# A change to a kernel

A Trainium2 kernel in Tile. Each change is traced through the code before it is run; then its result is given, and at the end why.

## The inputs

From the reference program:

~~~python
D_MODEL = 1024
BATCH = 1
SEQ = 1024
DEPTH = 2
GRID_W = 64
CTX_LEN = 256
N_ATT_HEADS = 4
ATT_HEAD_DIM = 64
ATT_V_DIM = 2 * ATT_HEAD_DIM
QK_WIDTH = N_ATT_HEADS * 2 * ATT_HEAD_DIM
ATT_WIDTH = N_ATT_HEADS * ATT_V_DIM
CONV_WIDTH = D_MODEL // 4
CONV_WIDTH_K = 3
FOURIER_WIDTH = D_MODEL // 4
FOURIER_GROUPS = 4
FOURIER_GROUP_DIM = FOURIER_WIDTH // FOURIER_GROUPS
MIX_WIDTH = ATT_WIDTH + CONV_WIDTH + FOURIER_WIDTH
IN_WIDTH = 2 * QK_WIDTH + ATT_WIDTH + 3 * CONV_WIDTH + FOURIER_WIDTH
SPLITS = (QK_WIDTH, 2 * QK_WIDTH, 2 * QK_WIDTH + ATT_WIDTH,
          2 * QK_WIDTH + ATT_WIDTH + CONV_WIDTH,
          2 * QK_WIDTH + ATT_WIDTH + 2 * CONV_WIDTH,
          2 * QK_WIDTH + ATT_WIDTH + 3 * CONV_WIDTH)
D_FF = 4 * D_MODEL
Q_BLOCK = 128
ROPE_BASE = 10000.0
LN_EPS = 1e-5
RMS_EPS = 1e-5
DEEPNORM_ALPHA = (2 * DEPTH) ** 0.25
DEEPNORM_BETA = (8 * DEPTH) ** -0.25
kernel_name = "hymba_diffattn_conv_fnet_deepnorm_trunk"
def setup_inputs(seed: int = 0) -> dict:
    key = jax.random.key(seed)
    ks = jax.random.split(key, 20)
    f32 = jnp.float32
    D = D_MODEL
    x = jax.random.normal(ks[0], (BATCH, SEQ, D), f32)
    c = jax.random.normal(ks[1], (BATCH, D), f32)
    ctx = jax.random.normal(ks[2], (BATCH, CTX_LEN, D), f32)
    c_ctx = jax.random.normal(ks[3], (D,), f32)
    w_mod = jax.random.normal(ks[4], (DEPTH, D, 6 * D), f32) * D ** -0.5
    b_mod = jax.random.normal(ks[5], (DEPTH, 6 * D), f32) * 0.02
    col_scale = jnp.ones((IN_WIDTH,), f32).at[2 * QK_WIDTH:2 * QK_WIDTH + ATT_WIDTH].set(DEEPNORM_BETA)
    w_in = jax.random.normal(ks[6], (DEPTH, D, IN_WIDTH), f32) * D ** -0.5 * col_scale
    diff_lambda = jax.random.normal(ks[7], (DEPTH, 4, ATT_HEAD_DIM), f32) * 0.1
    subln_w = 1.0 + 0.02 * jax.random.normal(ks[8], (DEPTH, ATT_V_DIM), f32)
    conv_w = jax.random.normal(ks[9], (DEPTH, CONV_WIDTH_K, CONV_WIDTH), f32) * CONV_WIDTH_K ** -0.5
    conv_b = jax.random.normal(ks[10], (DEPTH, CONV_WIDTH), f32) * 0.02
    w_out = jax.random.normal(ks[11], (DEPTH, MIX_WIDTH, D), f32) * MIX_WIDTH ** -0.5 * DEEPNORM_BETA
    ln1_g = 1.0 + 0.02 * jax.random.normal(ks[12], (DEPTH, D), f32)
    ln1_b = 0.02 * jax.random.normal(ks[13], (DEPTH, D), f32)
    w_up = jax.random.normal(ks[14], (DEPTH, D, D_FF), f32) * D ** -0.5 * DEEPNORM_BETA
    w_down = jax.random.normal(ks[15], (DEPTH, D_FF, D), f32) * D_FF ** -0.5 * DEEPNORM_BETA
    ln2_g = 1.0 + 0.02 * jax.random.normal(ks[16], (DEPTH, D), f32)
    ln2_b = 0.02 * jax.random.normal(ks[17], (DEPTH, D), f32)
    return {"x": x, "c": c, "ctx": ctx, "c_ctx": c_ctx, "w_mod": w_mod, "b_mod": b_mod,
            "w_in": w_in, "diff_lambda": diff_lambda, "subln_w": subln_w, "conv_w": conv_w,
            "conv_b": conv_b, "w_out": w_out, "ln1_g": ln1_g, "ln1_b": ln1_b, "w_up": w_up,
            "w_down": w_down, "ln2_g": ln2_g, "ln2_b": ln2_b}
def setup_inputs(seed=0):
    import zlib
    import numpy as np
    out = dict(_drawn_inputs(seed))
    spreads = {}
    factors = {'b_mod': 2.808, 'diff_lambda': 3.539, 'subln_w': 8.0, 'conv_b': 8.0}
    for name, (base, spread) in spreads.items():
        noise = np.random.default_rng([zlib.crc32(name.encode()), seed]).standard_normal(out[name].shape)
        drawn = base * np.exp(spread * noise) if base else spread * noise
        out[name] = __import__('jax').numpy.asarray(drawn.astype(out[name].dtype))
    for name, factor in factors.items():
        out[name] = (out[name] * factor).astype(out[name].dtype)
    return out
~~~

## The kernel

This version passes the check below. Parts that the changes do not touch are left out, as marked.

~~~python
import math
import numpy as np
import concourse.bacc as bacc
import concourse.bass as bass
import concourse.tile as tile
from concourse import mybir
from concourse.bass_utils import run_bass_kernel_spmd
F32 = mybir.dt.float32
F32R = mybir.dt.float32r
AF = mybir.ActivationFunctionType
ALU = mybir.AluOpType
AX = mybir.AxisListType
# ... lines 13 to 15 left out
SEQ = 1024
CTX = 256
TOK = SEQ + CTX
DEPTH = 2
NH = 4
FF = 4096
KT = D // 128
NFF = FF // 128
ALPHA = (2 * DEPTH) ** 0.25
# ... lines 25 to 30 left out
ORDER = ["k0 u0 u1 F k2 q0 c0 g0 k1 v0 c1 q1 q2 g1 q3 k3 v1", "k0 q0 v0 F u0 c0 g0 k1 q1 u1 c1 g1 k2 q2 k3 q3 v1"]
WQ = 2
BG = 4
DB = (1, 4, 5, 6, 7, 8)
UO = (0, 1, 1, 2, 3, 4, 4, 5)
UE = (0, 0, 1, 2, 3, 3, 4, 5)
RY = 1
PRE = 4
BGD = 1
PREK = 5
BGS = 3
FT = 0
# ... lines 43 to 48 stand in the diff
WOE = 1
WO = ((0, 0), (0, 1), (2, 0), (2, 1), (4, 0), (4, 1), (6, 0), (6, 1))
MANA = None
LAG = 3
HLOAD = (4, 1)
VLOAD = (2, 0)
SLICES = (3, 5, 8)
SQ = 'scalar'
def host_layout(a):
# ... lines 58 to 61 left out
    o["xT"] = xa.T.reshape(KT, 128, TOK)
# ... lines 63 to 80 left out
    o["lnr"] = ln
    o["lnc"] = ln.reshape(2, 4, KT, 128).transpose(3, 0, 1, 2)
    o["sub"] = a["subln_w"].T
    o["dl"] = a["diff_lambda"].reshape(1, 512)
    return {k: np.ascontiguousarray(v) for k, v in o.items()}
def const_arrays():
# ... lines 87 to 91 left out
    t = np.arange(SEQ)
# ... lines 93 to 112 left out
def chunks(n):
    out = []
    c = 0
    while c < n:
        out.append((c, min(512, n - c)))
        c += 512
    return out
class Prog:
    def __init__(self, nc, tc, a, out, pools):
        self.nc, self.tc, self.a, self.out = nc, tc, a, out
        self.cp, self.sp, self.pp, self.dp = pools
# ... lines 124 to 131 left out
    def nm(self, s):
        self.n += 1
        return f"{s}_{self.n}"
    def s5(self, dt=F32, shape=(128, 1280)):
        return self.sp.tile(list(shape), dt, tag="s5", bufs=self.N5, name=self.nm("a"))
    def s4(self, dt=F32, shape=(128, 1024)):
        return self.sp.tile(list(shape), dt, tag="s4", bufs=self.N4, name=self.nm("b"))
# ... lines 139 to 144 left out
    def p3(self):
        t = self.pp.tile([128, 3, 512], F32, tag="p3", bufs=2, name=self.nm("p"))
        return t.rearrange("p a b -> p (a b)")
    def p1(self):
        return self.pp.tile([128, 512], F32, tag="p1", bufs=2, name=self.nm("q"))
# ... lines 150 to 152 left out
    def load(self, dst, src):
        if dst.dtype == F32R:
            dst = dst.bitcast(F32)
        self.last_load = self.nc.sync.dma_start(dst, src).ins
# ... lines 157 to 160 left out
    def lo(self, out, x, hi, eng=None):
        (eng or self.nc.vector).tensor_tensor(out, x, hi, op=ALU.subtract)
    def mm3(self, out, lh, ll, rh, rl, start, stop):
        mm = self.nc.tensor.matmul
        mm(out, lh, rh, start=start, stop=False)
        mm(out, lh, rl, start=False, stop=False)
        mm(out, ll, rh, start=False, stop=stop)
    def wq_push(self, src, shape, los=None):
        self.wsrc.append((src, shape, los))
    def wq_fill(self, depth, eng=None):
        while self.wsrc and len(self.wrdy) < depth:
            src, shape, los = self.wsrc.pop(0)
            self.wrdy.append(self.wblock(src, shape, eng, los))
    def wget(self):
        self.wq_fill(1)
        return self.wrdy.pop(0)
    def run_bg(self, n):
        while n > 0 and self.bg:
            try:
                n -= next(self.bg[0])
            except StopIteration:
                self.bg.pop(0)
    def flush_bg(self):
        while self.bg:
            self.run_bg(1)
        while self.modtail:
            self.tailq.append(self.modtail.pop(0))
        self.flush_tails()
    def setup(self):
        nc = self.nc
        c = self.s4(F32, [128, KT, 2])
        self.load(c, self.a["cT"])
# ... lines 193 to 198 left out
        nc.vector.tensor_scalar(self.sT, self.sT, 1.0, None, op0=ALU.add)
# ... lines 200 to 207 left out
        self.grow = {}
# ... lines 209 to 232 left out
    def mod_jobs(self, idx):
# ... lines 234 to 237 left out
        def job(q, kt):
            cs = slice(256 * q, 256 * q + 256)
            def load():
                w = self.sp.tile([128, 2, 256], F32, tag="mw", bufs=2, name=self.nm("w"))
                with self.tc.issue_after(self.anchor):
                    self.load(w, self.a["wmr"][idx, :, kt:kt + 2, cs])
                return w
# ... lines 245 to 268 left out
        for load, run in self.mod_jobs(idx):
# ... lines 270 to 279 left out
        for i, (_, run) in enumerate(jobs):
# ... lines 281 to 288 left out
        ps = self.tailp()
# ... lines 290 to 310 left out
    def fold(self, l, which, lc, ch, vecs):
        nc = self.nc
        A = self.sm([128, 2, KT], bufs=4, tag="fold")
        B = self.sm([128, 2, KT], bufs=4, tag="fold")
        for v in vecs:
            nc.vector.tensor_tensor(A[:, v], self.lnc[:, lc, which], self.modc[:, l, ch + 1, v], op=ALU.mult)
            nc.vector.tensor_tensor(B[:, v], self.lnc[:, lc, which + 1], self.modc[:, l, ch + 1, v], op=ALU.mult)
            nc.vector.tensor_tensor(B[:, v], B[:, v], self.modc[:, l, ch, v], op=ALU.add)
        return A, B
    def first_xmod(self):
        nc = self.nc
        X, raw, wm, pm, rs = [], {}, {}, {}, {}
# ... lines 323 to 345 left out
        def fold(k):
            pt = self.p1()
            for i in range(2):
                nc.tensor.matmul(pt[:, 2 * i:2 * i + 2], rs[k][:, 128 * i:128 * i + 128], self.fold4,
                                 start=True, stop=True)
            for i in range(2):
                nc.vector.tensor_scalar(self.modc[:, 0, i, :, k], pt[:, 2 * i:2 * i + 2],
                                        self.bmc[:, 0, i, k:k + 1], float(i), op0=ALU.add, op1=ALU.add)
            x = raw.pop(k)[2]
            for v, sl in ((0, slice(0, SEQ)), (1, slice(SEQ, TOK))):
                nc.vector.tensor_scalar(x[:, sl], x[:, sl], self.modc[:, 0, 1, v, k:k + 1],
                                        self.modc[:, 0, 0, v, k:k + 1], op0=ALU.mult, op1=ALU.add)
            hi = self.s5(F32R)
            lo = self.s5(F32R)
            nc.scalar.copy(hi, x)
            h = TOK if k < KT - 1 else 640
            self.lo(lo[:, :h], x[:, :h], hi[:, :h], nc.gpsimd)
            if h < TOK:
                self.lo(lo[:, h:], x[:, h:], hi[:, h:])
            X.append((hi, lo))
        def part(kt, b):
# ... lines 367 to 374 left out
        ps = [self.p3(), self.p3()]
        self.wq_push(self.a["wi"][0, FB0], [128, KT, 128])
        self.wq_push(self.a["wi"][0, FB0 + 1], [128, KT, 128])
        W = []
        for i in range(KT + 2):
# ... lines 380 to 382 left out
            if i == 1:
                W = [self.wget(), self.wget()]
# ... lines 385 to 395 left out
        hi = self.s4(F32R, shape)
        lo = (los or self.s4)(F32R, shape)
# ... lines 398 to 400 left out
    def proj(self, X, n, bg=0):
        wh, wl = self.wget()
        self.wq_fill(self.WQ)
        ps = self.p3()
# ... lines 405 to 412 left out
    def pre(self, X, groups, per, ahead=0):
        ws = [self.wget() for _ in range(2)]
        self.wq_fill(ahead)
        ps = [None, None]
        for g in groups:
            if g is None:
                yield True
                continue
            c, w = g
            for i in range(2):
                if ps[i] is None:
                    ps[i] = self.p3()
                for kt in range(KT):
                    xh, xl = X[kt]
                    self.mm3(ps[i][:, c:c + w], ws[i][0][:, kt], ws[i][1][:, kt], xh[:, c:c + w], xl[:, c:c + w],
                             kt == 0, kt == KT - 1)
                    if kt % per == per - 1:
                        yield False
        self.ready = ps
# ... lines 432 to 443 left out
        hi = self.s5(F32R)
        lo = self.s5(F32R)
# ... lines 446 to 452 left out
    def vproj(self, X, l, pair):
# ... lines 454 to 456 left out
        for t in range(TOK // 128):
            ps = self.p1()
            sl = slice(128 * t, 128 * t + 128)
# ... lines 460 to 471 left out
    def mt_store(self, kt, hi, lo, n):
        g, i = self.MTG[kt]
        self.store(self.MT[g][0][i, :, :n], hi[:, :n])
        self.store(self.MT[g][1][i, :, :n], lo[:, :n])
    def mix_out(self, x, kt, n):
        hi = self.s5(F32R)
        lo = self.s5(F32R)
# ... lines 479 to 483 left out
        ps = self.proj(X, n)
# ... lines 485 to 488 left out
        ps = self.proj(X, n)
# ... lines 490 to 501 left out
        ps = self.proj(X, n)
# ... lines 503 to 543 left out
    def fourier2(self, n):
# ... lines 545 to 565 left out
        for b in range(2):
            hi, lo = comps[b]
            po = self.p3()
            for r0 in range(0, nr, 2):
# ... lines 570 to 578 left out
                for i in range(2):
                    sl = slice(128 * (r0 + i), 128 * (r0 + i) + 128)
# ... lines 581 to 593 left out
    def in_proj(self, X, l, PS=None):
        if MANA:
            with self.tc.manual_schedule(engines=MANA):
                self.in_proj_units(X, l, PS)
        else:
            self.in_proj_units(X, l, PS)
# ... lines 600 to 612 left out
    def in_proj_units(self, X, l, PS):
# ... lines 614 to 618 left out
        self.MT = [[self.dr([c, 128, TOK]) for _ in range(2)] for c in (4, 3, 1)]
# ... lines 620 to 625 left out
        st = {}
        for u in units:
# ... lines 628 to 641 left out
            elif u == "v0":
                for _ in self.vproj(X, l, 0):
                    pass
            elif u[0] == "u":
                st["z", b] = self.conv_u(X, n)
            elif u[0] == "c":
                st["y", b] = self.conv_gc(X, l, b, n, st["z", b])
            elif u[0] == "g":
                self.conv_gb(X, b, n, st["y", b])
# ... lines 651 to 653 left out
    def v_load(self, h):
        v = self.s4(F32, [128, 8, 128]), self.s4(F32, [128, 2, 128])
        c = slice(128 * (h % 2), 128 * (h % 2) + 128)
        self.load(v[0], self.Vd[h // 2][:, :8, c])
        self.load(v[1], self.Vd[h // 2][:, 8:, c])
        return v
    def head_load(self, h, l):
        n = TOK if l == 0 else SEQ
# ... lines 662 to 664 left out
        for p in range(2):
            r = slice(64 * p, 64 * p + 64)
            q = self.s5(F32R)
            self.load(q[0:64, :n], qh[r, :n])
            self.load(q[64:128, :n], ql[r, :n])
            k = self.s5(F32R), self.s5(F32R)
            for i in range(2):
                self.load(k[0][64 * i:64 * i + 64], kh[r])
                self.load(k[1][64 * i:64 * i + 64], kl[r])
            Q.append(q)
            K.append(k)
        return Q, K
    def att_S(self, h, qb, keys, p):
        nc = self.nc
        Q, K = self.heads[h]
        k0 = 128 * keys[0]
        nkey = 128 * len(keys)
        qs = slice(128 * qb, 128 * qb + 128)
        ps = self.p3()
        for c, w in chunks(nkey):
            ks = slice(k0 + c, k0 + c + w)
# ... lines 686 to 690 left out
    def att_C(self, l, h, b, sums):
        nc = self.nc
        Q, K = self.heads[h]
        qs = slice(SEQ + 128 * b, SEQ + 128 * b + 128)
        ks = slice(SEQ, TOK)
        ps = self.p3()
# ... lines 697 to 702 left out
        e = self.s4(F32, [128, 512])
# ... lines 704 to 708 left out
    def att_mixc(self, l, e, S):
# ... lines 710 to 713 left out
        nc.vector.scalar_tensor_tensor(e[:, :256], e[:, 256:512], cf, e[:, :256], op0=ALU.mult, op1=ALU.add)
    def att_X(self, ps, mx, nkey, s):
        e = self.s5()
        self.nc.scalar.activation(e[:, :nkey], ps[:, :nkey], AF.Exp, bias=mx, accum_out=s)
        return e
    def att_mix(self, l, nkey, E, S, w):
# ... lines 720 to 723 left out
        if w:
            nc.vector.scalar_tensor_tensor(E[0][:, :w], E[1][:, :w], cf, E[0][:, :w], op0=ALU.mult, op1=ALU.add)
        if nkey > w:
            r = slice(w, nkey)
            nc.gpsimd.tensor_scalar(E[1][:, r], E[1][:, r], cf, 0.0, op0=ALU.mult, op1=ALU.add)
            nc.gpsimd.tensor_tensor(E[0][:, r], E[1][:, r], E[0][:, r], op=ALU.add)
    def att_T(self, E, Ec, aT, b, g):
        nc = self.nc
        pt = self.p1().rearrange("p (a q) -> p a q", q=128)
        src = [E[0][:, c:c + 128] for c in range(512 * g, min(512 * g + 512, TOK), 128)]
# ... lines 734 to 736 left out
        for i, e in enumerate(src):
# ... lines 738 to 744 left out
    def att_AV(self, h, qb, ctx, aT, oT):
# ... lines 746 to 758 left out
        else:
            nc.vector.tensor_copy(oT[:, 128 * qb:128 * qb + 256], po[:, :256])
            if ctx:
                nc.vector.tensor_copy(oT[:, SEQ:TOK], po[:, 256:512])
    def att_stat(self, n, oT, sums, m, split=False):
        nc = self.nc
        nb = n // 128
        sq = self.s5()
# ... lines 767 to 776 left out
        ps = self.p1()
# ... lines 778 to 783 left out
        nc.vector.scalar_tensor_tensor(ms, pv, 1.0 / 128, ms, op0=ALU.mult, op1=ALU.add)
        nc.gpsimd.tensor_tensor(ms, ms, self.mhalf[:, :nb], op=ALU.pow)
        yield
    def att_fin(self, l, h, oT, sums, m):
        nc = self.nc
        n = TOK if l == 0 else SEQ
# ... lines 790 to 795 left out
        yield
        dm = self.dr([10, 128])
        self.store(dm[0:nb], mr[0:nb])
        mb = self.s5()
        self.load(mb[:, :n], dm.rearrange("a b -> (a b)")[None, :n].to_broadcast([128, n]))
        yield
        nc.gpsimd.tensor_tensor(oT[:, :n], oT[:, :n], mb[:, :n], op=ALU.mult)
        yield
# ... lines 804 to 809 stand in the diff
                                       op0=ALU.mult, op1=ALU.subtract)
        yield
        self.mt_store(h, hi, lo, n)
    def att_last(self, l, oT, sums, m):
# ... lines 814 to 820 stand in the diff
                t = c // 128 + i
                nc.tensor.transpose(pt[:, 128 * i:128 * i + 128], m[:, t:t + 1].to_broadcast([128, 128]),
                                    self.ident)
            cs = slice(c, c + w)
            nc.vector.scalar_tensor_tensor(oT[:, cs], oT[:, cs], self.sub[:, l:l + 1], pt[:, :w],
                                           op0=ALU.mult, op1=ALU.mult)
            nc.scalar.copy(hi[:, cs], oT[:, cs])
            self.lo(lo[:, cs], oT[:, cs], hi[:, cs])
# ... lines 829 to 835 stand in the diff
            for j in range(4):
                for b in range(2):
                    jobs.append((h, 2 * j, b, l == 0 and j == CT[h]))
        st = {}
        tails = []
        self.vh = {}
        def run_tails():
            for f in list(tails):
                try:
                    next(f)
                except StopIteration:
                    tails.remove(f)
        def v1(k):
            for _ in range(k):
                try:
                    next(self.v1)
                except StopIteration:
                    pass
        N = len(jobs)
        avq = []
        def av():
# ... lines 857 to 862 stand in the diff
            k = i - LAG
            if 0 <= k < N:
                kh, kqb, kb, kc = jobs[k]
                if kb == 0:
                    st["aT", kh, kqb] = [self.s4(F32, [128, 4, 256]) for _ in range(3)]
                E, Ec = st[k][0], st[k][2]
                T = [self.att_T(E, Ec and Ec[0], st["aT", kh, kqb], kb, g) for g in range(3)]
            def t(g):
                if g < len(T):
                    next(T[g])
            def c(g):
                if g < len(T):
                    next(T[g], None)
            if i < N:
                h, qb, b, ctx = jobs[i]
                if qb == 0 and b == 0:
                    st["h", h] = (self.s5(), self.sm([128, 10], bufs=3, tag="sums"),
                                  self.sm([128, 10], bufs=3, tag="mrow"))
# ... lines 881 to 886 stand in the diff
                v1(V1[1 + 2 * i])
            t(0)
            av()
            c(0)
            if i < N:
                e0 = self.att_X(*a0, TOK, S[0])
            if 0 < i <= N:
                j = st[i - 1]
                self.att_mix(l, TOK, j[0], j[1], MIXD if i < N - 1 else MIXE)
                if j[2]:
                    self.att_mixc(l, *j[2])
            if i < N:
# ... lines 899 to 906 stand in the diff
                e1 = self.att_X(*a1, TOK, S[1])
# ... lines 908 to 914 stand in the diff
                if h + 1 < NH:
                    if (qb, b) == HLOAD:
                        self.heads[h + 1] = self.head_load(h + 1, l)
                    if (qb, b) == VLOAD:
                        self.vh[h + 1] = self.v_load(h + 1)
                if h == NH - 1 and (qb, b) in WO:
                    self.wq_fill(1 + len(self.wrdy), WOE and self.nc.gpsimd)
            if 0 <= k < N:
                st.pop(k)
                if kb == 1:
                    avq.append(self.att_AV(kh, kqb, kc, st.pop(("aT", kh, kqb)), st["h", kh][0]))
                elif kh and kqb == 2:
# ... lines 927 to 938 stand in the diff
        for i in range(2):
            nc.vector.bn_stats(st[:, i], y[:, 512 * i:512 * i + 512])
        mv = self.sm([128, 2], bufs=4, tag="mv")
        nc.vector.bn_aggr(mv, st)
        r = self.sm([128, 1], bufs=12)
        nc.vector.tensor_scalar(r, mv[:, 1:2], LN_EPS, None, op0=ALU.add)
        nc.gpsimd.tensor_tensor(r, r, self.mhalf[:, 0:1], op=ALU.pow)
        m = self.sm([128, 1], bufs=12)
        nc.vector.scalar_tensor_tensor(m, mv[:, 0:1], -1.0, r, op0=ALU.mult, op1=ALU.mult)
        return r, m, mv[:, 0:1]
    def layernorm(self, y):
        r, m, _ = self.stats(y)
        self.nc.scalar.activation(y, y, AF.Identity, bias=m, scale=r)
    def bcast(self, ap):
        t = self.s4()
        self.load(t, ap.to_broadcast([128, D]))
        return t
    def to_T(self, ys, A, B, v, X, t0):
        nc = self.nc
        w = 128 * len(ys)
        for kp in range(KT // 2):
            pt = self.p1()
            tmp = self.s4(F32, [128, 512])
            for k in range(2):
                kt = 2 * kp + k
                for i, y in enumerate(ys):
                    nc.tensor.transpose(pt[:, w * k + 128 * i:w * k + 128 * i + 128],
                                        y[:, 128 * kt:128 * kt + 128], self.ident)
            for k in range(2):
                kt = 2 * kp + k
                hi, lo = X[kt]
                sl = slice(t0, t0 + w)
                pk = pt[:, w * k:w * k + w]
                tk = tmp[:, w * k:w * k + w]
                nc.scalar.activation(hi[:, sl], pk, AF.Identity, bias=B[:, v, kt:kt + 1],
                                     scale=A[:, v, kt:kt + 1])
                if k:
                    nc.vector.tensor_scalar(tk, pk, A[:, v, kt:kt + 1], B[:, v, kt:kt + 1],
                                            op0=ALU.mult, op1=ALU.add)
                else:
                    nc.scalar.activation(tk, pk, AF.Identity, bias=B[:, v, kt:kt + 1],
# ... lines 980 to 1092 stand in the diff
        G = {}
        def job(q, t):
            cs = slice(512 * q, 512 * q + 512)
            def load():
                if q not in G:
                    G[q] = [[self.sp.tile([128, 256], F32, tag="ma", bufs=4, name=self.nm("m")) for _ in range(2)]
                            for _ in range(2)]
                    for i in range(2):
                        c = slice(512 * q + 256 * i, 512 * q + 256 * i + 256)
                        for j in range(2):
                            self.load(G[q][j][i], self.a["lnr"][l, j:j + 1, c].to_broadcast([128, 256]))
                w = self.sp.tile([128, 2, 256], F32, tag="mw", bufs=2, name=self.nm("w"))
                self.load(w.rearrange("p a b -> p (a b)"), self.yn[t][:, cs])
                return w
            def run(w):
                for i in range(2):
                    nc.vector.tensor_tensor(w[:, i], w[:, i], G[q][0][i], op=ALU.mult)
                    nc.vector.tensor_tensor(w[:, i], w[:, i], G[q][1][i], op=ALU.add)
# ... lines 1111 to 1114 left out
            return load, run
        return [job(q, t) for q in range(2) for t in range(T)]
    def mlp_seq(self, l):
        seq = [("u", 0), ("u", 1), ("u", 2)]
        J = NFF // 2
        for j in range(J - 1 - l):
            seq.append(("d", j))
            seq += [("u", f) for f in (2 * j + 3, 2 * j + 4) if f < NFF]
        if l:
            seq.append(("u", NFF - 1))
        return seq
    def mlp_push(self, l):
        self.WQ = 2
        for k, i in self.mlp_seq(l):
            if k == "u":
                self.wq_push(self.a["wu"][l, i], [128, KT, 128])
            else:
                for e in range(2):
                    self.wq_push(self.a["wd"][l, 2 * i + e], [128, D])
    def mlp(self, X2, l):
        with self.tc.manual_schedule():
            self.mlp_steps(X2, l)
    def wload(self):
        if self.wsrc:
            src, shape, _ = self.wsrc.pop(0)
            raw = self.s4(F32, shape)
            self.load(raw, src)
            self.wraw.append(raw)
    def wconv(self, eng=None, late=False):
        if self.wraw:
            raw = self.wraw.pop(0)
            hi, lo = self.s4(F32R, raw.shape), self.s4(F32R, raw.shape)
            self.nc.scalar.copy(hi, raw)
            self.wlo = lambda: self.lo(lo, raw, hi, eng)
            if not late:
                self.wlo()
            self.wrdy.append((hi, lo))
    def mlp_steps(self, X2, l):
        nc = self.nc
        n = TOK if l == 0 else SEQ
        T = n // 128
        nd = NFF // 2 - 1 - l
        self.acc = []
        self.gs = {}
        self.wraw = []
# ... lines 1160 to 1162 left out
        jobs = self.resid_jobs(l, T)
# ... lines 1164 to 1167 left out
        tails = []
        def lo():
            if los:
                los.pop(0)()
        def evac(f, ps, split=False):
            r, hi, lw = self.s5(), self.s5(F32R), self.s5(F32R)
            H[f] = hi, lw
            for c, w in chunks(n) if split else [(0, n)]:
# ... lines 1176 to 1179 left out
                los.append(lambda s=s: self.lo(lw[:, s], r[:, s], hi[:, s]))
        def back(k=1):
            for _ in range(k):
                next(bg, None)
        def tail():
            while self.tailq:
                tails.append(self.tailq.pop(0))
            for f in list(tails):
                if next(f, 0) == 0:
                    tails.remove(f)
        def u(f, tasks, split=False):
            wh, wl = self.wrdy.pop(0)
            ps = self.p3()
            self.tailp = self.p1
            h = 0
            for c, w in chunks(n):
                for k0 in (0, 4):
                    for kt in range(k0, k0 + 4):
                        xh, xl = X2[kt]
                        self.mm3(ps[:, c:c + w], wh[:, kt], wl[:, kt], xh[:, c:c + w], xl[:, c:c + w],
# ... lines 1200 to 1205 left out
            while tails:
                tail()
            self.tailp = self.p3
# ... lines 1209 to 1212 left out
        def evac_part(f, ps, c, w):
            if f not in H:
                H[f] = self.s5(F32R), self.s5(F32R), self.s5()
# ... lines 1216 to 1220 left out
            los.append(lambda: self.lo(lw[:, s], r[:, s], hi[:, s]))
        def d(j, tasks, post=None):
            W = [self.wrdy.pop(0) for _ in range(2)]
            Hj = [H.pop(2 * j), H.pop(2 * j + 1)]
            for t in range(T):
                sl = slice(128 * t, 128 * t + 128)
                if j == 0:
                    self.acc.append(self.s4())
                for c in (0, 512):
                    ps = self.p1()
                    for i in range(2):
                        self.mm3(ps, Hj[i][0][:, sl], Hj[i][1][:, sl], W[i][0][:, c:c + 512], W[i][1][:, c:c + 512],
# ... lines 1233 to 1236 left out
                    else:
                        nc.vector.tensor_tensor(a, ps, a, op=ALU.add)
                if post:
                    post(t)
                for g in tasks.get(t, ()):
                    g()
            while tails:
                tail()
        xr = {}
        def rload(t):
            if t < T:
                xr[t] = self.s4()
                self.load(xr[t], self.X2d[t])
        def fold_res(t):
            if t < T:
# ... lines 1252 to 1273 left out
        ld, cv = self.wload, self.wconv
# ... lines 1275 to 1289 left out
        for j in range(nd):
            last = j == nd - 1
# ... lines 1292 to 1336 left out
    def finish_last(self, l, H, lo):
        nc = self.nc
        T = SEQ // 128
        lg = self.bcast(self.a["lnr"][l, 2:3])
        lb = self.bcast(self.a["lnr"][l, 3:4])
        W = self.lastW
        P = {}
        halves = (slice(0, 512), slice(512, 1024))
        def mm(t, c, r):
            sl = slice(128 * t, 128 * t + 128)
# ... lines 1347 to 1362 left out
        st, o = {}, {}
        for t in range(T):
# ... lines 1365 to 1370 left out
            for k, c in enumerate((0, 512)):
                mm(t, c, range(3, 4) if t == 0 else range(4))
                nc.vector.tensor_tensor(y[:, c:c + 512], P.pop((t, c)), y[:, c:c + 512], op=ALU.add)
# ... lines 1374 to 1378 left out
            if t == T - 1:
# ... lines 1380 to 1383 left out
            nc.vector.tensor_scalar(r, mv[:, 1:2], LN_EPS, None, op0=ALU.add)
            nc.gpsimd.tensor_tensor(r, r, self.mhalf[:, 0:1], op=ALU.pow)
            st[t] = r, mv
        x = self.s4()
        for c in halves:
            nc.vector.scalar_tensor_tensor(y[:, c], y[:, c], mv[:, 0:1], lg[:, c], op0=ALU.subtract, op1=ALU.mult)
        for c in halves:
            nc.vector.scalar_tensor_tensor(x[:, c], y[:, c], r, lb[:, c], op0=ALU.mult, op1=ALU.add)
            self.store(self.out[128 * t:128 * t + 128, c], x[:, c])
    def finish(self, l):
        with self.tc.manual_schedule():
            return self.finish_steps(l)
    def finish_steps(self, l):
        nc = self.nc
        T = TOK // 128
        A, B = self.fold(l + 1, 2, l, 0, (0, 1))
        W = {0: self.lastW, 1: []}
        X, F = [], []
        st, raws = {}, []
        self.xres = {}
        self.wraw = []
        def wraw(f):
            raw = self.s4()
            self.load(raw, self.a["wd"][l, f])
            raws.append(raw)
        def wmul(i):
            nc.gpsimd.tensor_tensor(raws[i], raws[i], self.gs[1], op=ALU.mult)
        def wconv():
            raw = raws.pop(0)
            hi, lo = self.s5(F32R, [128, D]), self.s5(F32R, [128, D])
            nc.scalar.copy(hi, raw)
            self.lo(lo, raw, hi, nc.gpsimd)
            W[1].append((hi, lo))
        def fin(t):
            r, mv = st.pop(t)
# ... lines 1419 to 1422 left out
            if t < 8:
                self.xres[t] = self.dr([128, D])
                self.store(self.xres[t], y)
        def down(t):
            sl = slice(128 * t, 128 * t + 128)
            y = self.acc[t]
            s6 = self.sm([128, 2, 6], bufs=3)
            for k, c in enumerate((0, 512)):
                ps = self.p1()
                for i in range(2):
                    hh, hl = self.lastH[i]
                    wh, wl = W[int(t >= 8)][i]
                    self.mm3(ps, hh[:, sl], hl[:, sl], wh[:, c:c + 512], wl[:, c:c + 512], i == 0, i == 1)
                nc.vector.tensor_tensor(y[:, c:c + 512], ps, y[:, c:c + 512], op=ALU.add)
                nc.vector.bn_stats(s6[:, k], y[:, c:c + 512])
                if k == 0 and t:
                    fin(t - 1)
# ... lines 1440 to 1442 left out
            nc.vector.tensor_scalar(r, mv[:, 1:2], LN_EPS, None, op0=ALU.add)
            nc.gpsimd.tensor_tensor(r, r, self.mhalf[:, 0:1], op=ALU.pow)
            st[t] = r, mv
        def turn(t0, nt, kts, pt):
            w = 128 * nt
            tmp = self.s4(F32, [128, len(kts), w])
            for i, kt in enumerate(kts):
                for j in range(nt):
                    nc.tensor.transpose(pt[:, w * i + 128 * j:w * i + 128 * j + 128],
                                        self.acc[t0 + j][:, 128 * kt:128 * kt + 128], self.ident)
            v = int(t0 >= 8)
            sl = slice(128 * t0, 128 * t0 + w)
            for i, kt in reversed(list(enumerate(kts))):
                hi, lo = X[kt]
                pk = pt[:, w * i:w * i + w]
                s, b = A[:, v, kt:kt + 1], B[:, v, kt:kt + 1]
                if kt % 2:
                    nc.vector.tensor_scalar(tmp[:, i], pk, s, b, op0=ALU.mult, op1=ALU.add)
                else:
                    nc.scalar.activation(tmp[:, i], pk, AF.Identity, bias=b, scale=s)
                    nc.scalar.activation(hi[:, sl], pk, AF.Identity, bias=b, scale=s)
                    self.lo(lo[:, sl], tmp[:, i], hi[:, sl], nc.gpsimd)
            for i, kt in enumerate(kts):
                if kt % 2:
                    hi, lo = X[kt]
                    nc.scalar.copy(hi[:, sl], tmp[:, i])
                    self.lo(lo[:, sl], tmp[:, i], hi[:, sl], nc.gpsimd)
        def part(i, kt, c, w):
            wh, wl = F[i]
            self.mm3(ps[i][:, c:c + w], wh[:, kt], wl[:, kt], X[kt][0][:, c:c + w], X[kt][1][:, c:c + w],
                     kt == 0, kt == KT - 1)
        self.in_push(l + 1)
        wraw(NFF - 2)
        wraw(NFF - 1)
        for t in range(T):
            down(t)
            if t < 2:
                wmul(t)
                self.wload()
            if t in (2, 3):
                wconv()
            if t == 4:
                self.wconv(nc.gpsimd)
            if t == 4:
                X += [(self.s5(F32R), self.s5(F32R)) for _ in range(KT)]
            if 5 <= t <= 8:
                turn(0, 4, (2 * t - 10, 2 * t - 9), self.p3())
            if t == 8:
                self.wconv(nc.vector, True)
        self.wlo()
        fin(T - 1)
        F += [self.wrdy.pop(0), self.wrdy.pop(0)]
        ps = [self.p3(), self.p3()]
        seq = [(0, kt) for kt in range(FO)]
        for kt in range(FO, KT):
            seq += [(1, kt - FO), (0, kt)]
        seq += [(1, kt) for kt in range(KT - FO, KT)]
        for kt in range(KT):
            for i, k in seq[2 * kt:2 * kt + 2]:
                part(i, k, 0, 512)
            if kt >= FT:
                turn(4, 4, (kt - FT,), self.p1())
        for kt in range(KT):
            if kt < FT:
                turn(4, 4, (KT - FT + kt,), self.p1())
            for i in range(2):
                part(i, kt, 512, 512)
            if kt % 2 == 1:
                turn(8, 2, (kt - 1, kt), self.p1())
            if kt == 0:
                self.wload()
        self.wconv()
        for i in range(2):
            for kt in range(KT):
                part(i, kt, 1024, 256)
        self.ready = ps
        return X
def build(nc, a, out, upto=99):
    Prog.N5, Prog.N4 = 25, 20
    with tile.TileContext(nc, schedule_with_timeline_sim=True) as tc:
        with tc.tile_pool(name="cp", bufs=1) as cp, tc.tile_pool(name="sp", bufs=1) as sp, \
             tc.tile_pool(name="pp", bufs=1, space=PSUM) as pp, \
             tc.tile_pool(name="dp", bufs=1, space=DRAM) as dp:
            P = Prog(nc, tc, a, out, (cp, sp, pp, dp))
            with tc.manual_schedule():
                P.setup()
                X, PS = P.first_xmod()
            P.anchor = P.last_load
            P.small_loads()
            P.lam()
# ... lines 1533 to 1544 stand in the diff
                    step += 1
    return P
def kernel(**inputs):
    arr = host_layout(inputs)
    arr.update(const_arrays())
    nc = bacc.Bacc("TRN2", target_bir_lowering=False, num_devices=1, dynamic_dma_scratch_size=1024)
    a = {k: nc.dram_tensor(k, list(v.shape), F32, kind="ExternalInput").ap() for k, v in arr.items()}
    out = nc.dram_tensor("out", [SEQ, D], F32, kind="ExternalOutput").ap()
    build(nc, a, out)
    r = run_bass_kernel_spmd(nc, [arr], core_ids=[0])
    return np.asarray(r.results[0]["out"]).reshape(1, SEQ, D)
~~~

## The check

Each version is built for the chip and then run in the instruction-level simulator with its race detector on. The run must end, and the outputs must be finite and agree with the reference within bounds. A version can fail by a data race, a semaphore race, a deadlock, NaN or inf, wrong values, a read of memory that it has not written, or a refusal by the build. The simulator fills memory that was never written with NaN and refuses most reads of bytes that still belong to an earlier tile. Tile gives a tile its slot at its first write; tiles of one tag take their slots in the order in which the code first writes them, while other ready work may be reordered; a deadlock over slots is found when the kernel is built.

## Change 1, to the kernel above

~~~diff
--- before.py
+++ after.py
@@ -43,6 +43,9 @@
 FL = 2
 FO = 4
 MIXD = 512
+OKT = (4, 5, 6, 7, 0, 1, 2, 3)
+FI = ((0, 0, 0), (0, 1, 1), (0, 1, 1), (1, 1, 1))
+FE = (1, 1, 1, 1, 1, 1)
 MIXE = 512
 CT = (3, 3, 3, 3)
 V1 = (1, 2, 1, 2, 1, 2, 1)
@@ -804,6 +807,7 @@
         yield
         hi = self.s5(F32R)
         lo = self.s5(F32R)
+        self.hl[h] = hi, lo
         nc.scalar.activation(hi[:, :n], oT[:, :n], AF.Copy, scale=self.sub[:, l:l + 1])
         yield
         nc.vector.scalar_tensor_tensor(lo[:, :n], oT[:, :n], self.sub[:, l:l + 1], hi[:, :n],
@@ -814,7 +818,7 @@
         nc = self.nc
         n = TOK if l == 0 else SEQ
         yield from self.att_stat(n, oT, sums, m, True)
-        hi, lo = self.last
+        hi, lo = self.hl[3]
         for c, w in chunks(n):
             pt = self.p1()
             for i in range(w // 128):
@@ -829,7 +833,7 @@
             yield
     def attention(self, l):
         with self.tc.manual_schedule():
-            self.attention_steps(l)
+            return self.attention_steps(l)
     def attention_steps(self, l):
         jobs = []
         for h in range(NH):
@@ -857,6 +861,8 @@
             if avq and next(avq[0]):
                 tails.append(avq.pop(0))
         keys = range(10)
+        self.hl = {}
+        O = self.out_proj_setup(l)
         v1(V1[0])
         for i in range(N + LAG + 1):
             T = []
@@ -881,6 +887,11 @@
                 sums = st["h", h][1]
                 S = [sums[:, qb + b:qb + b + 1], self.sm([128, 1], bufs=12)]
             run_tails()
+            if i == N:
+                O.start()
+            if i >= N:
+                run_tails()
+                O.fill(FI[i - N][0])
             if i < N:
                 a0 = self.att_S(h, qb + b, keys, 0)
             if i < 3:
@@ -899,8 +910,12 @@
                 a1 = self.att_S(h, qb + b, keys, 1)
             if i < 3:
                 v1(V1[2 + 2 * i])
+            if i >= N:
+                O.fill(FI[i - N][1])
             t(1)
             av()
+            if i >= N:
+                O.fill(FI[i - N][2])
             t(2)
             c(1)
             if i < N:
@@ -908,7 +923,7 @@
                 st[i] = (e0, e1), S, self.att_C(l, h, b, sums) if ctx else None
             c(2)
             if i == 2:
-                for kt in range(KT):
+                for kt in OKT:
                     self.wq_push(self.a["wo"][l, kt], [128, D], self.s5)
                 self.vh[0] = self.v_load(0)
             if i < N:
@@ -927,12 +942,21 @@
                     tails.append(self.att_fin(l, kh - 1, *st["h", kh - 1]))
         while avq:
             av()
+            O.fill(FE[0])
         run_tails()
-        self.last = self.s5(F32R), self.s5(F32R)
-        self.fin = self.att_last(l, *st["h", NH - 1])
-        next(self.fin)
-        self.wq_fill(8)
-        self.tails = tails
+        self.hl[3] = self.s5(F32R), self.s5(F32R)
+        fin = self.att_last(l, *st["h", NH - 1])
+        for k in FE[1:]:
+            next(fin, None)
+            run_tails()
+            O.fill(k)
+        for _ in fin:
+            pass
+        self.mt_store(3, *self.hl[3], TOK if l == 0 else SEQ)
+        while tails:
+            run_tails()
+        O.fill(99)
+        return O.finish()
     def stats(self, y):
         nc = self.nc
         st = self.sm([128, 2, 6], bufs=3)
@@ -980,113 +1004,128 @@
                                          scale=A[:, v, kt:kt + 1])
                 self.lo(lo[:, sl], tk, hi[:, sl], nc.gpsimd)
             yield
-    def out_proj(self, l):
+    def out_proj_setup(self, l):
         nc = self.nc
         n = TOK if l == 0 else SEQ
         T = n // 128
-        W = [self.wget() for kt in range(KT)]
-        A, B = self.fold(l, 0, l, 3, (0, 1) if l == 0 else (0,))
-        if l:
-            lg = self.bcast(self.a["lnr"][l - 1, 2:3])
-            lb = self.bcast(self.a["lnr"][l - 1, 3:4])
-            nc.scalar.mul(lg, lg, ALPHA)
-            nc.scalar.mul(lb, lb, ALPHA)
+        W, ld, gs, X2, xr, ys = {}, {}, {}, [], {}, {}
+        st = {}
         self.yn = {}
-        gs = {}
-        X2 = []
-        ld = {}
-        work = []
-        def step(k=1):
-            for _ in range(k):
-                if work:
-                    try:
-                        next(work[0])
-                    except StopIteration:
-                        work.pop(0)
-                        step()
-        def mload(t, parts=((0, 4, 8), (1, 0, 3))):
+        def mload(t, parts):
             sl = slice(128 * t, 128 * t + 128)
             if t not in ld:
-                ld[t] = (self.s4(F32R, [128, KT, 128]), self.s4(F32R, [128, KT, 128]), self.p3())
+                ld[t] = [self.s4(F32R, [128, KT, 128]), self.s4(F32R, [128, KT, 128])]
             for g, k0, k1 in parts:
                 for i in range(2):
-                    self.load(ld[t][i][:, k0:k1], self.MT[g][i][:, :, sl].rearrange("k p t -> p k t"))
-        order = (4, 5, 6, 7, 0, 1, 2, 3)
-        def mms(t, c, part=3):
+                    self.load(ld[t][i][:, k0:k1], self.MT[g][i][0:k1 - k0, :, sl].rearrange("k p t -> p k t"))
+        def rload(t):
+            if t < T:
+                v = int(t >= 8)
+                if v not in gs:
+                    gs[v] = self.bcast(self.grow[(l, 2, v)])
+                xr[t] = self.s4()
+                self.load(xr[t], self.xres[t])
+        def mms(t, c, kts):
+            if len(ld[t]) < 3:
+                ld[t].append(self.p3())
             mh, ml, ps = ld[t]
             sl = slice(128 * t, 128 * t + 128)
-            for i, kt in enumerate(order):
-                if (i < 7 and part & 1) or (i == 7 and part & 2):
-                    lh, ll = (mh[:, kt], ml[:, kt]) if i < 7 else (self.last[0][:, sl], self.last[1][:, sl])
-                    self.mm3(ps[:, c:c + 512], lh, ll, W[kt][0][:, c:c + 512],
-                             W[kt][1][:, c:c + 512], i == 0, i == KT - 1)
+            for kt in kts:
+                if kt not in W:
+                    W[kt] = self.wget()
+                lh, ll = mh[:, kt], ml[:, kt]
+                if kt in (2, 3) and t < 2:
+                    lh, ll = self.hl[kt][0][:, sl], self.hl[kt][1][:, sl]
+                self.mm3(ps[:, c:c + 512], lh, ll, W[kt][0][:, c:c + 512],
+                         W[kt][1][:, c:c + 512], kt == OKT[0], kt == OKT[-1])
+        pieces = [(t, c, OKT[k:k + 2]) for k in (0, 2, 4) for t in (0, 1) for c in (0, 512)]
+        pieces += [(t, c, (2,)) for t in (0, 1) for c in (0, 512)]
+        def start():
+            for t in range(2):
+                mload(t, ((0, 4, 8), (1, 0, 2)))
+            st["AB"] = self.fold(l, 0, l, 3, (0, 1) if l == 0 else (0,))
+            self.mlp_push(l)
+        def fill(k):
+            while k > 0 and pieces and (len(pieces) > 4 or 2 in self.hl):
+                mms(*pieces.pop(0))
+                k -= 1
         def post(t):
             ps = ld.pop(t)[2]
             v = int(t >= 8)
-            if v not in gs:
-                gs[v] = self.bcast(self.grow[(l, 2, v)])
-            xr = self.s4()
-            self.load(xr, self.xres[t])
+            x = xr.pop(t)
             y = self.s4()
+            if l:
+                nc.gpsimd.tensor_tensor(x, x, st["lg"], op=ALU.mult)
+                nc.gpsimd.tensor_tensor(x, x, st["lb"], op=ALU.add)
             nc.vector.tensor_tensor(y, ps[:, :D], gs[v], op=ALU.mult)
             if l:
-                nc.gpsimd.tensor_tensor(xr, xr, lg, op=ALU.mult)
-                nc.gpsimd.tensor_tensor(xr, xr, lb, op=ALU.add)
-                nc.vector.tensor_tensor(y, y, xr, op=ALU.add)
+                nc.vector.tensor_tensor(y, y, x, op=ALU.add)
             else:
-                nc.vector.scalar_tensor_tensor(y, xr, ALPHA, y, op0=ALU.mult, op1=ALU.add)
+                nc.vector.scalar_tensor_tensor(y, x, ALPHA, y, op0=ALU.mult, op1=ALU.add)
             self.layernorm(y)
             self.yn[t] = self.dr([128, D])
             self.store(self.yn[t], y)
-            return y
-        self.mlp_push(l)
-        ys = {}
-        for t in range(2):
-            mload(t, ((0, 4, 8),))
-        for f in self.tails:
-            for _ in f:
-                pass
-        for t in range(2):
-            mload(t, ((1, 0, 3),))
-        mms(0, 0, 1)
-        next(self.fin)
-        mms(0, 512, 1)
-        next(self.fin)
-        mms(1, 0, 1)
-        for _ in self.fin:
+            ys[t] = y
+        work = []
+        def step():
+            if work:
+                try:
+                    next(work[0])
+                except StopIteration:
+                    work.pop(0)
+                    step()
+        def turn(t):
+            work.append(self.to_T([ys.pop(t), ys.pop(t + 1)], *st["AB"], int(t >= 8), X2, 128 * t))
+        def finish():
+            if l:
+                for k, j in (("lg", 2), ("lb", 3)):
+                    st[k] = self.bcast(self.a["lnr"][l - 1, j:j + 1])
+                    nc.scalar.mul(st[k], st[k], ALPHA)
+            rload(0)
+            rload(1)
+            self.wraw = []
+            for t in range(T):
+                if t == T - 1:
+                    self.wload()
+                for c in (0, 512):
+                    if t < 2:
+                        mms(t, c, (3,))
+                    else:
+                        for k in (0, 4):
+                            mms(t, c, OKT[k:k + 4])
+                            step()
+                post(t)
+                if t + 2 < T:
+                    mload(t + 2, ((0, 4, 8), (1, 0, 3), (2, 3, 4)))
+                rload(t + 2)
+                if t == 1:
+                    X2.extend((self.s5(F32R), self.s5(F32R)) for _ in range(KT))
+                if t % 2 and t < T - 1:
+                    turn(t - 1)
+                if t == T - 1:
+                    self.wconv()
+                    self.wload()
+                    self.wconv()
+            while work:
+                step()
+            turn(T - 2)
+            if l == 0:
+                groups = [(0, 512), (512, 512), None, (1024, 256)]
+            else:
+                groups = [(0, 512), (512, 256), None, (768, 256)]
+            k = 0
+            for f in self.pre(X2, groups, PRE):
+                k += 1
+                if f:
+                    while work:
+                        step()
+                elif k >= PREK:
+                    step()
+            return X2
+        class O:
             pass
-        mms(1, 512, 1)
-        for t in range(T):
-            if t >= 2:
-                mload(t)
-            if t == T - 1:
-                self.wq_fill(1)
-            for c in (0, 512):
-                mms(t, c, 2 if t < 2 else 3)
-                step()
-            if t == T - 1:
-                self.wq_fill(2)
-            ys[t] = post(t)
-            if t == 1:
-                X2 += [(self.s5(F32R), self.s5(F32R)) for _ in range(KT)]
-            if t % 2 == 0 and t >= 2:
-                work.append(self.to_T([ys.pop(t - 2), ys.pop(t - 1)], A, B, int(t - 2 >= 8), X2, 128 * (t - 2)))
-        last = self.to_T([ys.pop(T - 2), ys.pop(T - 1)], A, B, int(T - 2 >= 8), X2, 128 * (T - 2))
-        while work:
-            step()
-        if l == 0:
-            groups = [(0, 512), (512, 512), None, (1024, 256)]
-        else:
-            groups = [(0, 512), (512, 256), None, (768, 256)]
-        k = 0
-        for f in self.pre(X2, groups, PRE, 1):
-            k += 1
-            if f:
-                for _ in last:
-                    pass
-            elif k >= PREK:
-                next(last, None)
-        return X2
+        O.start, O.fill, O.finish = start, fill, finish
+        return O
     def resid_jobs(self, l, T):
         nc = self.nc
         self.X2d = {t: self.dr([128, D]) for t in range(T)}
@@ -1533,12 +1572,12 @@
             P.xres = {t: a["xn"][128 * t:128 * t + 128] for t in range(10)}
             step = 0
             for l in range(DEPTH):
-                for f in (lambda: P.in_proj(X, l, PS if l == 0 else None), lambda: P.attention(l), lambda: P.out_proj(l),
+                for f in (lambda: P.in_proj(X, l, PS if l == 0 else None), lambda: P.attention(l), lambda: None,
                           lambda: P.mlp(X2, l), lambda: None if l else P.finish(l)):
                     if step >= upto:
                         return P
                     r = f()
-                    if step % 5 == 2:
+                    if step % 5 == 1:
                         X2 = r
                     if step % 5 == 4:
                         X = r
~~~

### Trace

1. Hunks in the diff's order.
 - New constants `OKT`, `FI`, `FE`.
 - `att_fin` records `self.hl[h]` (two s5 tiles); `att_last` reads `self.hl[3]`.
 - `attention` returns its result.
 - The attention loop creates `O`, calls `O.start()` at i = 32, and places fills (PE, p3 tag).
 - `wo` blocks are pushed in `OKT` order.
 - The attention end drains AV, `fin` and tails, adds `mt_store(3, ...)`, and calls `O.finish()`.
 - `out_proj` becomes `out_proj_setup`, with prefetched `ld` and `xr` (s4), lazy `W`, `wload`/`wconv`, and `pre` without its last argument 1.
 - `build` takes `X2` from step 1 of each five.

2. Weight order. Does each `W[kt] = self.wget()` receive its own block? Pushes go 4,5,6,7,0,1,2,3. `WO` has eight entries, each running `self.wq_fill(1 + len(self.wrdy), ...)`, so eight blocks are ready by i = 31. Piece 1 is (0,0,(4,5)) and pops 4 and 5; piece 5 pops 6 and 7; piece 9 pops 0 and 1; piece 13 pops 2; `finish` pops 3. `mlp_push` at i = 32 only appends to `wsrc`, and `wq_fill(1)` adds nothing while `wrdy` is nonempty. The orders agree.

3. Accumulation. `start` is kt == 4 and `stop` is kt == 3. For t = 0, c = 0 the order is 4,5 / 6,7 / 0,1 / 2 / 3. Pieces of other (t, c) come between, but columns 0:512 and 512:1024 of a [128,3,512] fp32 tile are separate 2 KiB banks, and t = 0 and t = 1 have separate tiles. The Trainium skill's PSUM page says a first-matmul flag clears bits only over its own bank and quadrants, so no open group loses its bits.

4. Can a fill read `self.hl[2]` too early? The key appears in the step that writes `hi`; `lo` is written one `run_tails` later. The guard `2 in self.hl` alone would let the unwritten `lo` through, so the trips are counted. `att_fin` for head 2 is appended at k = 26, i = 29. It runs at i = 30 and 31, then twice each at 32, 33, 34 and 35: ten steps before the loop ends, an eleventh after it. Fills: `FI` gives 0, 2, 2, 3 = 7. The `while avq` loop adds one per remaining call, and `FE[1:]` five more. Piece 13, the first with kt = 2, comes around the fourth of those. The printed steps of `att_fin` number about eight, with a few lines unseen. `lo` is therefore written before the read, with some margin. Anything left is done by `O.fill(99)` after `while tails: run_tails()`.

5. What does `ld` hold for t < 2? `start` loads columns 0..1 and 4..7. Columns 2 and 3 are not loaded, but `if kt in (2, 3) and t < 2` replaces both operands by `hl`. For t >= 2, `mload` takes groups (0,4,8), (1,0,3), (2,3,4), covering all eight. `MT[g][i][0:k1 - k0]` is 4, 3 and 1 rows, matching `for c in (4, 3, 1)`. The row for kt = 3 is written by the new `self.mt_store(3, ...)` before `O.finish()`. `MTG` itself is left out; the group sizes fit (2, 0). DRAM tile dependencies order store and load.

6. PSUM slots. p3 has two. `att_S` and `att_C` run only for i < 32, and the first fill is at i = 33, so both slots go to `ld[0]` and `ld[1]` and stay until `post`. `att_T`, `att_stat` and `att_last` print `self.p1()`. The allocation of `po` in `att_AV` is left out, and so are lines 790-795. A `po` in p3 first written at i = 35 would wait for `ld[0]`, whose release lies beyond AV in PE order. The reads of `po` stop at column 512, which one p1 tile holds. This stays open.

7. s4 in attention's end, capacity 20, l = 0. At i = 32: eight `wo` hi, V 2, two ctx `e`, aT of (3,4) 3 and at most 3 of (3,2): 18. The four `ld` tiles make 22. The excess waits for AV of (3,2), which is PE work and needs none of the blocked sync loads. At i = 33: 8 + 4 + 2 + 2 + 3 = 19, and the first aT of (3,6) makes 20. The second needs one release before `c(1)`. Two `av()` calls precede it and should finish one of the three old tiles, if AV takes about four calls. The third is written in `c(2)`, after `t(2)` has read `e` of job 30. No cycle follows from what is printed, though the margin is thin.

8. s4 in `finish`, l = 1: `W` 8, `lg`, `lb`, `gs` make 11. After t = 1, `ld` 4, `xr` 2 and `ys` 2 bring 19. `tmp` of `to_T` makes 20, exactly the capacity. Trip t = 2 takes four steps, finishing all four kp, so y0 and y1 go: 17. Then `ld[2]` goes (15), y2 comes (16), `xr[2]` goes (15), and two `ld` plus one `xr` bring 18. t = 3 returns to 19. At t = 7 there is no prefetch: 15 before `wload`, 16 with it, then the eight `W` tiles go and `wconv` has room. For l = 0 the fixed part is 9, later 10 with `gs[1]`, so it is lower.

9. s5, capacity 25. X2 needs 16, first written at t = 2, beside eight `wo` lo tiles: 24. The `hl[2]` and `hl[3]` tiles are last read by matmuls of t < 2 and the stores. Before that, 8 + 4 + oT + `sq` is 14. It fits.

10. Transpose order. `turn` covers (0,1) up to (6,7) for T = 10; then `while work: step()` and `turn(8)`. `pre` reads X2 columns 0..1023 first. At `None` it yields True and `while work: step()` completes columns 1024..1279 before (1024, 256) is read. For l = 1 the border is 768. `post` uses gpsimd only on SBUF tiles; PSUM is read by vector. `xr` is loaded before each `pop`.

11. The queue into `mlp`. `wload`, `wconv`, `wload`, `wconv` leave two blocks, which `pre` takes. With `ahead=0`, `wrdy` is empty on entry, where one block (u2) stood before. `u` does `self.wrdy.pop(0)`. Whether a load and conversion precede u(2) stands in lines 1160-1167 and 1275-1289, left out. An empty pop would stop the build. This cannot be closed from the printed lines.

12. `build`: step % 5 == 1 stores X2 from attention, step 2 returns None and is ignored, and step 3 uses X2. `attention` returns `attention_steps`, which returns `O.finish()`. `fold` at i = 32 takes two of four slots.

13. Weighing. No printed line leads to a fault. Open are the `po` tag, the tight s4 count at i = 33 and the entry state of `mlp`; the first two would give a build-time deadlock, the last a build stop. The riskiest new access is `self.hl[2]` in the fills, closed by the trip count and by `while tails: run_tails()` ahead of `O.fill(99)`. The forecast is a pass with moderate confidence.

Verdict before the run: it passes the check (chance of passing: 64 in 100).

### Result

The version passed the check.

## Why change 1 passed

A near version deadlocked:

~~~text
DeadlockException: Deadlock detected!
Tile b_2923_17383 (needed by I-17385, InstDMACopy from kernel.py::159) is waiting for a slot of tag 's4' of pool 'sp' (bufs=20); all of that tag's slots are held by b_2726_16605, b_2746_16670, b_2760_16727, b_2778_16788, b_2794_16847, b_2812_16909, b_2827_16969, b_2846_17042, b_2883_17286, b_2884_17289, b_2885_17292, b_2888_17298, b_2889_17299, b_2890_17312, b_2896_17330, b_2897_17332, b_2898_17333, b_2899_17346, b_2905_17364, b_2922_17382.
Tile q_2929_17451 (needed by I-17453, InstMatmult from kernel.py::989) is waiting for a slot of tag 'p1' of pool 'pp' (bufs=2); all of that tag's slots are held by q_2925_17403, q_2927_17427.
[cut]
~~~

From that version to this one:

~~~diff
--- before.py
+++ after.py
@@ -1086,6 +1086,4 @@
             self.wraw = []
             for t in range(T):
-                if t + 2 < T:
-                    mload(t + 2, ((0, 4, 8), (1, 0, 3), (2, 3, 4)))
                 if t == T - 1:
                     self.wload()
@@ -1098,4 +1096,6 @@
                             step()
                 post(t)
+                if t + 2 < T:
+                    mload(t + 2, ((0, 4, 8), (1, 0, 3), (2, 3, 4)))
                 rload(t + 2)
                 if t == 1:
~~~

The tightest place is the prefetch in `finish`, layer 1. After `post(1)` and its prefetch, tag s4 holds 8 `W` hi tiles, `lg`, `lb`, `gs[0]`, the four tiles of `ld[2]` and `ld[3]`, two `xr` and two `ys`: 19 of 20. The one free slot serves the `tmp` tiles of `to_T`. `mload(t + 2, ...)` stands after `post(t)`, so `ld[4]` comes only after the four `step()` calls have freed y0 and y1 and the matmuls have freed `ld[2]`.

The near version ran `mload(4)` at the head of trip 2: 19 + 2 = 21. Counting names through the code gives `b_2922` and `b_2923` as the `ld[4]` pair. `b_2922` is the last of the 20 holders, and the DMA into `b_2923` waits. The `tmp` tiles come after it in tag order, so likely nothing evacuates `q_2925` and `q_2927`. The transposes of the third `step()`, into `q_2929`, then get no p1 slot, and the last matmuls of trip 2 stand behind them on the tensor queue. Neither `ld[2]` nor the two `ys` are released. The message shows both waits; the rest of the ring is cut.

The rule, from the stated slot order and the message: tiles of one tag take slots in the code's first-write order, so an early prefetch that finds too few free slots blocks the evacuations that would free its slots, where these first write temporaries of the same tag after it. No program was built, so no chip is reached.

The trace in hindsight. The forecast was right. Step 8 decided it: 11 fixed tiles, 19 after t = 1, `tmp` as the 20th, and `ld[4]` only after y0, y1 and `ld[2]` are gone. Recounted, 19, 17, 15, 16, 15, 18, 19 and 15 all hold. It did not spell out the p1 and tensor-queue half of the ring, and step 13 ranked `self.hl[2]` as the riskiest access instead of this spot.

Steps 4, 6, 7 and 11 rested on left-out lines: the yields of `att_fin`, the tag of `po`, the pace of `att_AV`, the start of `mlp_steps`. The pass settles for this build that none of them deadlocks, reads unwritten data or pops an empty `wrdy`.

To carry over. When a prefetch moves within a loop whose tag is nearly full, count that tag's live tiles at the new place, including the temporaries first written after it, and check whether those temporaries are what frees the slots.
